# A change to a kernel

A Trainium2 kernel in Tile. Each change is traced through the code before it is run; then its result is given, and at the end why.

## The inputs

From the reference program:

~~~python
D_MODEL = 1024
BATCH = 1
SEQ = 256
DEPTH = 2
CTX_LEN = 256
GRID_W = 64
HEAD_DIM = 64
A_Q_HEADS = 6
A_KV_HEADS = 2
F_GROUPS = 4
F_GROUP_CH = 64
C_Q_HEADS = 6
C_KV_HEADS = 2
WINDOW = 128
Q_BLOCK = 128
ROPE_THETA = 10000.0
AXIS_ROT = HEAD_DIM // 2
D_FF = -(-8 * D_MODEL // (3 * 256)) * 256
NORM_EPS = 1e-6
NEG_INF = -1e30
Q_A_W = A_Q_HEADS * HEAD_DIM
KV_A_W = A_KV_HEADS * HEAD_DIM
F_W = F_GROUPS * F_GROUP_CH
Q_C_W = C_Q_HEADS * HEAD_DIM
KV_C_W = C_KV_HEADS * HEAD_DIM
IN_WIDTH = Q_A_W + 2 * KV_A_W + F_W + Q_C_W + 2 * KV_C_W
MIX_WIDTH = Q_A_W + F_W + Q_C_W
RMS_EPS = 1e-6
N_BRANCH = 3
A_HEADS = 6
A_WIDTH = A_HEADS * HEAD_DIM
A_BLOCK = 256
A_TOPK = 3
A_QCHUNK = 32
B_HEADS = 6
B_WIDTH = B_HEADS * HEAD_DIM
B_KV_DIM = HEAD_DIM
B_TOPK = 256
B_IDX_HEADS = 4
B_IDX_DIM = HEAD_DIM
B_QCHUNK = 128
C_GROUPS = ((128, 1), (512, 4), (2048, 16))
C_SLOTS = 4
C_HEADS = C_SLOTS * len(C_GROUPS)
C_WIDTH = C_SLOTS * HEAD_DIM
C_BLOCK = 128
def setup_inputs(seed=0):
    out = dict(first_inputs(seed))
    for name, value in second_inputs(seed + 1).items():
        if name != "x":
            out[name + "_2"] = value
    return out
def setup_inputs(seed=0):
    import zlib
    import numpy as np
    out = dict(_drawn_inputs(seed))
    spreads = {}
    factors = {'b_ada': 2.869,
     'g_mix': 3.531,
     'q_norm': 8.0,
     'k_norm': 8.0,
     'sink': 8.0,
     'norm_g_2': 3.952,
     'final_norm_g_2': 2.824}
    for name, (base, spread) in spreads.items():
        noise = np.random.default_rng([zlib.crc32(name.encode()), seed]).standard_normal(out[name].shape)
        drawn = base * np.exp(spread * noise) if base else spread * noise
        out[name] = jnp.asarray(drawn.astype(out[name].dtype))
    for name, factor in factors.items():
        out[name] = (out[name] * factor).astype(out[name].dtype)
    return out
~~~

## The kernel

This version passes the check below. Parts that the changes do not touch are left out, as marked.

~~~python
from contextlib import ExitStack, contextmanager
import numpy as np
import concourse.bass as bass
import concourse.tile as tile
from concourse import mybir
F32 = mybir.dt.float32
BF16 = mybir.dt.bfloat16
F32R = mybir.dt.float32r
I32 = mybir.dt.int32
AF = mybir.ActivationFunctionType
ALU = mybir.AluOpType
AX = mybir.AxisListType
PSUM = bass.MemoryType.PSUM
NOSYNC = mybir.DependencyInfo(mybir.DependencyClass.NoSync, mybir.DependencyReason.DATA)
P = 128
KT = 8
D = 1024
FT = 22
RAW = 2048
BIG = -1e31
EPS = 1e-6
FF_GROUPS = (8, 8, 6)
OUT_A = 3
def out_groups(kt):
    s = RAW // (kt * P) if kt > 3 else 4
    return [(m, min(m + s, KT)) for m in range(0, KT, s)]
MIX_COLS = np.concatenate([np.arange(384, 512), np.arange(1280, 1408), np.arange(512, 640), np.arange(1408, 1536),
                           np.arange(0, 384), np.arange(640, 768), np.arange(768, 896), np.arange(896, 1280)])
def _off2():
    w = (384,) * 4 + (384, 64, 64, 384, 256, 64, 4, 768, 768, 768, 256, 3072)
    return [0] + [int(v) for v in np.cumsum(w)]
O2 = _off2()
def _r(i, a=0, b=None):
    return np.arange(O2[i] + a, O2[i + 1] if b is None else O2[i] + b)
def in2_chunks():
    ch = [np.concatenate([_r(8), _r(9), _r(5), _r(6), _r(10)]), _r(4), _r(1), _r(0), _r(2)]
    for pr in range(2):
        for i in (12, 11, 13):
            ch.append(np.concatenate([_r(i, 256 * g + 128 * pr, 256 * g + 128 * pr + 128) for g in range(3)]))
    ch += [np.concatenate([_r(7), _r(3, 0, 128)]), np.concatenate([_r(3, 128, 384), _r(14)])]
    mg = np.concatenate([_r(15, D * g + P * m, D * g + P * m + P) for m in range(KT) for g in range(3)])
    return ch, [mg[384 * m:384 * m + 384] for m in range(KT)]
IN2_W = [len(c) for c in in2_chunks()[0]]
def lay(w):
    k, n = w.shape
    return np.ascontiguousarray(w.reshape(k // P, P, n).transpose(1, 0, 2)).reshape(P, -1)
def lay_pieces(pieces):
    out, i = [], 0
    while i < len(pieces):
        j, n = i, 0
        while j < len(pieces) and n + pieces[j].shape[1] <= RAW:
            n += pieces[j].shape[1]
            j += 1
        out.append(np.concatenate(pieces[i:j], 1).reshape(-1))
        i = j
    return np.concatenate(out)
def lay_rows(w, cols):
    w = w[:, cols]
    return lay_pieces([lay(w[2 * P * i:2 * P * i + 2 * P]) for i in range(len(w) // (2 * P))])
def lay_cols(w, cols):
    w = w[:, cols]
    return lay_pieces([lay(w[:, c:c + P]) for c in range(0, w.shape[1], P)])
def _swap_sign(c, s):
    cc = np.concatenate([c, c], -1)
    ss = np.concatenate([-s, s], -1)
    t = lambda v: v.reshape(2, P, 64).transpose(1, 0, 2).reshape(P, -1)
    return t(cc), t(ss)
def constants():
# ... lines 69 to 71 left out
    col = np.tile(np.arange(64, dtype=f), 4)
# ... lines 73 to 88 left out
    cc = np.kron(np.eye(2), np.cos(b)) / 8
    sc = -np.kron(np.eye(2), np.sin(b)) / 8
    one = np.concatenate([cs, cc, sc, c1, s1], 1).astype(f)
# ... lines 92 to 100 left out
    return np.eye(P, dtype=f), one, win, two
# ... lines 102 to 105 left out
    ident, one, win, two = constants()
# ... lines 107 to 140 left out
class Weights:
    def __init__(self, b, src, off, sizes):
# ... lines 143 to 145 left out
        while i < len(sizes):
# ... lines 147 to 150 left out
            raw = b.wp.tile([P, RAW], F32, tag="raw", name="raw", bufs=b.raw_bufs)
# ... lines 152 to 154 left out
            for m in sizes[i:j]:
                hi, lo = [b.wp.tile([P, 1024], F32R, tag=t, name=t, bufs=b.w_bufs) for t in ("whi", "wlo")]
# ... lines 157 to 166 left out
    def __init__(self, b, src, off, w, n=KT // 2):
        self.w = w
        super().__init__(b, src, off, [2 * w] * n)
    def get(self, k):
        hi, lo = self.parts[k // 2]
        s = slice(k % 2 * self.w, (k % 2 + 1) * self.w)
        return hi[:, s], lo[:, s]
class WCols(Weights):
    def __init__(self, b, src, off, kt, n):
        super().__init__(b, src, off, [kt * P] * n)
    def get(self, m, k):
        hi, lo = self.parts[m]
        return hi[:, k * P:k * P + P], lo[:, k * P:k * P + P]
def ranked(key):
    def wrap(f):
        def g(self, *a, **k):
            off = self.rank[key]
            self.tc.cur_priority -= off
            r = f(self, *a, **k)
            self.tc.cur_priority += off
            return r
        return g
    return wrap
class Build:
# ... lines 191 to 201 left out
    ada_gap = (), ((1, 10), (1, 11))
    ada_ffn = {1: ((0, 11),), 2: ((0, 10),), 4: ((1, 0),), 6: ((1, 1),), 8: ((1, 3),), 9: ((1, 2),)}, {}
    rank = {"weights": 100, "weigh": -200, "qk": -200, "rope": -300, "hd2": -300, "rows": -60, "together": 3000}
    def __init__(self, ctx, tc, d, out):
        self.tc, self.nc, self.d, self.out = tc, tc.nc, d, out
        nc = self.nc
        self.cp = ctx.enter_context(tc.tile_pool(name="cp", bufs=1))
        self.wp = ctx.enter_context(tc.tile_pool(name="wp", bufs=1))
        self.sp = ctx.enter_context(tc.tile_pool(name="sp", bufs=2))
        self.ps = ctx.enter_context(tc.tile_pool(name="ps", bufs=1, space=PSUM))
# ... lines 212 to 214 left out
        self.ident = self.cp.tile([P, P], F32, name="ident")
        nc.sync.dma_start(self.ident, d["ident"])
        self.ident_r = self.cp.tile([P, P], F32R, name="ident_r")
        nc.scalar.copy(self.ident_r, self.ident)
        self.ones = self.cp.tile([P, 1], F32, name="ones")
        nc.vector.memset(self.ones, 1.0)
        self.vec = self.cp.tile([P, 2 * 64 + 32], F32, name="vec")
    def bank(self, tag, dt=F32):
        if tag == "mm" and "mx" in self.phase_banks:
            self.turn += 1
            tag = "mx" if self.turn % 3 == 0 else tag
        pool, n = (self.ps, self.banks[tag]) if tag in self.banks else (self.pp, self.phase_banks[tag])
        return pool.tile([P, 512], dt, tag=tag, name=tag, bufs=n)
    def phase(self, banks):
        self.end_phase()
        self.phase_banks = banks
        self.phases += 1
        self.pp_cm = ExitStack()
        self.pp = self.pp_cm.enter_context(self.tc.tile_pool(name=f"ps{self.phases}", bufs=1, space=PSUM, reuse_waits="tile"))
    def end_phase(self):
        if self.pp is not None:
            self.pp_cm.close()
            self.pp = None
    @contextmanager
    def together(self, after):
        def add(ins):
            for a in todo:
                self.tc.add_manual_dep(getattr(ins, "ins", ins), getattr(a, "ins", a).name, NOSYNC, reason="one after the other")
            todo.clear()
        todo = list(after)
        self.tc.cur_priority -= self.rank["together"]
        yield add
        self.tc.cur_priority += self.rank["together"]
    def link(self, ins):
        if self.linked is not None:
            if self.linked:
                self.tc.add_manual_dep(getattr(ins, "ins", ins), self.linked[-1], NOSYNC, reason="in turn")
            self.linked.append(getattr(ins, "ins", ins).name)
    def mm3(self, out, lhs, rhs, start, stop):
        nc = self.nc
        self.link(nc.tensor.matmul(out, lhs[0], rhs[0], start=start, stop=False))
        self.link(nc.tensor.matmul(out, lhs[0], rhs[1], start=False, stop=False))
        self.link(nc.tensor.matmul(out, lhs[1], rhs[0], start=False, stop=stop))
    def rsqrt(self, v, n, name):
        nc = self.nc
        y = self.sp.tile([P, 32], F32, tag="rs_y", name=name, bufs=4)[:, :n]
        t = self.sp.tile([P, 32], F32, tag="rs_t", name=name + "_t", bufs=2)[:, :n]
        nc.vector.tensor_scalar(y.bitcast(I32), v.bitcast(I32), 1, None, op0=ALU.logical_shift_right)
        nc.vector.tensor_scalar(y.bitcast(I32), y.bitcast(I32), -1.0, float(0x5F376800), op0=ALU.mult, op1=ALU.add)
        for _ in range(3):
            nc.vector.tensor_tensor(t, y, y, op=ALU.mult)
            nc.vector.scalar_tensor_tensor(t, t, -0.5, v, op0=ALU.mult, op1=ALU.mult)
            nc.vector.scalar_tensor_tensor(y, t, 1.5, y, op0=ALU.add, op1=ALU.mult)
        return y
    def sum_cols(self, acc, n, ps=None):
        ps = self.bank("tr") if ps is None else ps
        for j in range(n):
            self.link(self.nc.tensor.matmul(ps[:, j:j + 1], acc[:, j * P:(j + 1) * P], self.ones, start=True, stop=True))
        return ps[:, :n]
    def mean_eps(self, ps, n, width, name):
        v = self.sp.tile([P, 32], F32, tag="ms", name=name, bufs=4)[:, :n]
        self.nc.vector.tensor_scalar(v, ps, 1.0 / width, EPS, op0=ALU.mult, op1=ALU.add)
        return v
    def spread(self, r, n):
        ps = self.bank("tr")
        for j in range(n):
            self.link(self.nc.tensor.transpose(ps[:, j * P:(j + 1) * P], r[:, j:j + 1].to_broadcast([P, P]), self.ident))
        return ps[:, :n * P]
    def half(self, k, i):
        return [a[:, i * 256:i * 256 + 256] for a in self.U[k]]
    def square_sum(self, acc, k, streams, scale=None):
        nc = self.nc
        c = slice(streams[0] * 256, streams[-1] * 256 + 256)
        sq = acc if k == 0 else self.np.tile([P, 512], F32, tag="sq", name="sq", bufs=2)
        for s in streams:
            o = sq[:, s * 256:s * 256 + 256]
            if scale is None:
                nc.scalar.activation(o, self.xs[s][:, k], AF.Square)
            else:
                nc.scalar.activation(o, self.xs[s][:, k], AF.Square, scale=scale)
        if k:
            nc.vector.tensor_tensor(acc[:, c], acc[:, c], sq[:, c], op=ALU.add)
    def proj(self, ch, m, acts, c, tag="mm", ps=None):
        ps = self.bank(tag) if ps is None else ps
        c = slice(0, c) if isinstance(c, int) else c
        kt = len(acts)
        for k in range(kt):
            hi, lo = acts[k]
            self.mm3(ps[:, c], ch.get(m, k), (hi[:, c], lo[:, c]), k == 0, k == kt - 1)
        return ps
    def proj_t(self, ch, acts, tiles=(0, 1), tags=("mm", "mm")):
        ps = [self.bank(tag) for tag in tags[:len(tiles)]]
        for i in range(KT // 2):
            for j, t in enumerate(tiles):
                for k in (2 * i, 2 * i + 1):
                    hi, lo = acts[k]
                    s = slice(t * P, (t + 1) * P)
                    self.mm3(ps[j][:, :ch.w], (hi[:, s], lo[:, s]), ch.get(k), k == 0, k == KT - 1)
        return ps
    @ranked("rope")
    def rope(self, raw, cos, sin, h, name):
        nc = self.nc
        t1 = self.ap.tile([P, 384], F32, tag="t1", name=name + "1", bufs=2)[:, :h * 64]
        t2 = self.ap.tile([P, 384], F32, tag="t2", name=name + "2", bufs=1)[:, :h * 64]
        v = lambda a: a.rearrange("p (h d) -> p h d", d=64)
        w = lambda a: a.rearrange("p (h two d) -> p h two d", two=2, d=32)
        if cos.shape[-1] == 64 and len(cos.shape) == 2:
            c = cos[:, None, :].to_broadcast([P, h, 64])
            s = sin.rearrange("p (two d) -> p two d", two=2)[:, None].to_broadcast([P, h, 2, 32])
        else:
            c = cos
            s = sin.rearrange("p h (two d) -> p h two d", two=2)
        nc.gpsimd.tensor_tensor(w(t2), w(raw)[:, :, ::-1, :], s, op=ALU.mult)
        nc.vector.tensor_tensor(v(t1), v(raw), c, op=ALU.mult)
        nc.vector.tensor_tensor(t1, t1, t2, op=ALU.add)
        return t1
    @ranked("qk")
    def to_qt(self, q, h, dst):
        nc = self.nc
        qs = self.ap.tile([P, 6, P], F32R, tag="qs", name="qs", bufs=1)
        v = q.rearrange("p (h d) -> p h d", d=64)
        nc.scalar.copy(qs[:, :h, 0:64], v)
        nc.vector.tensor_tensor(qs[:, :h, 64:128], v, qs[:, :h, 0:64].bitcast(F32), op=ALU.subtract)
        for h0 in range(0, h, 4):
            n = min(4, h - h0)
            ps = self.bank("tq", F32R)
            for j in range(n):
                nc.tensor.transpose(ps[:, j * P:(j + 1) * P], qs[:, h0 + j, :], self.ident_r)
            src = ps[:, :n * P].bitcast(F32).rearrange("p (h t) -> p h t", t=P)
            nc.scalar.copy(dst[:, h0:h0 + n, :], src)
    @ranked("qk")
    def to_kt(self, k, h, dsts, t):
        nc = self.nc
        ks = self.ap.tile([P, 6, P], F32R, tag="qs", name="ks", bufs=1)
        v = k.rearrange("p (h d) -> p h d", d=64)
        nc.scalar.copy(ks[:, :h, 64:128], v)
        nc.vector.tensor_tensor(ks[:, :h, 0:64], v, ks[:, :h, 64:128].bitcast(F32), op=ALU.subtract)
        h0 = 0
        for dst in dsts:
            n = min(dst.shape[1], h - h0)
            ps = self.bank("tq", F32R)
            for j in range(n):
                nc.tensor.transpose(ps[:, j * P:(j + 1) * P], ks[:, h0 + j, :], self.ident_r)
            src = ps[:, :n * P].bitcast(F32).rearrange("p (h t) -> p h t", t=P)
            c = slice(t * P, (t + 1) * P)
            nc.scalar.copy(dst[:, :n, 0, c], src)
            nc.scalar.copy(dst[0:64, :n, 1, c], src[64:128])
            nc.vector.tensor_copy(dst[64:128, :n, 1, c], src[0:64])
            h0 += n
    def ada_chunk(self, l, c, tag="mm"):
        raws, loads = self.ada_load(l, c, self.wp, "raw", self.raw_bufs)
        ps = self.bank(tag)
        with self.together(loads) as add:
            for i in (1, 0):
                for ins in self.ada_half(ps, raws, i, 1):
                    add(ins)
        self.tc.cur_priority -= self.rank["rows"]
        self.ada_columns(l, c, ps, self.b1, 1)
        self.tc.cur_priority += self.rank["rows"]
    def ada_load(self, l, c, pool, tag, bufs):
        raws, loads = [], []
        for i in range(2):
            off = (l * 12 + c) * P * 4096 + i * P * RAW
            raws.append(pool.tile([P, RAW], F32, tag=tag, name=tag, bufs=bufs))
            loads.append(self.nc.sync.dma_start(raws[i], self.d["w_ada"][off:off + P * RAW].rearrange("(p f) -> p f", p=P)))
        return raws, loads
    def ada_half(self, ps, raws, i, first=0):
        made = []
        for g in range(4):
            made.append(self.nc.tensor.matmul(ps[32 * g:32 * g + 32, :], self.s32[:, 4 * i + g, :], raws[i][:, 512 * g:512 * g + 512],
                                              start=i == first, stop=i != first))
            self.link(made[-1])
        return made
    def ada_columns(self, l, c, ps, pool, bufs):
        nc = self.nc
        rows = pool.tile([P, 512], F32, tag="rows", name="rows", bufs=bufs)
        nc.scalar.copy(rows, ps)
        for j in range(4):
            self.link(nc.tensor.transpose(ps[:, j * P:(j + 1) * P], rows[:, j * P:(j + 1) * P], self.ident))
        dst = self.mod[l][:, c * 4:c * 4 + 4, :]
        b = self.vec[:, l * 64 + c * 4:l * 64 + c * 4 + 4]
        nc.vector.tensor_reduce(dst, ps.rearrange("p (j g a) -> p j a g", j=4, g=4)[:, :, 0:2, :], axis=AX.X, op=ALU.add)
        nc.vector.tensor_tensor(dst, dst, b[:, :, None].to_broadcast([P, 4, 2]), op=ALU.add)
    def gain(self, l, which, ks=range(KT)):
        a, n = ks[0], len(ks)
        j = 8 + 24 * which + a
        g = self.vec[:, l * 64 + 48 + 8 * which + a:l * 64 + 48 + 8 * which + a + n]
        self.nc.vector.scalar_tensor_tensor(self.gm[l, which][:, a:a + n], self.mod[l][:, j:j + n, :], 1.0,
                                            g[:, :, None].to_broadcast([P, n, 2]), op0=ALU.add, op1=ALU.mult)
    def norm_row(self, s):
        rb = self.acc[:, s * 256:s * 256 + 256]
        v = self.mean_eps(self.sum_cols(rb, 2), 2, D, "ms")
        self.nc.scalar.copy(rb, self.spread(self.rsqrt(v, 2, "rn"), 2))
        return rb
    def modulate(self, out, rb, l, which, s, ks=range(KT)):
        nc = self.nc
        c = slice(s * 256, s * 256 + 256)
        gm, jsh = self.gm[l, which], 3 * which
        for k in ks:
            hi, lo = out[k]
            t = self.np.tile([P, 256], F32, tag="nt", name="nt", bufs=self.nt_bufs)
            sh = self.mod[l][:, jsh * 8 + k, s:s + 1]
            nc.vector.scalar_tensor_tensor(t, self.xs[s][:, k], gm[:, k, s:s + 1], rb, op0=ALU.mult, op1=ALU.mult)
            nc.scalar.activation(hi[:, c], t, AF.Identity, bias=sh, scale=1.0)
            nc.vector.scalar_tensor_tensor(lo[:, c], t, sh, hi[:, c].bitcast(F32), op0=ALU.add, op1=ALU.subtract)
    def parts(self, pool, tag, n=KT):
        return [[pool.tile([P, 512], F32R, tag=tag + a, name=tag + a, bufs=KT) for a in "hl"] for _ in range(n)]
    def head_rms(self, raws, h, c0):
        nc = self.nc
        n = len(raws) * h
        ss = self.sp.tile([P, 32], F32, tag="hss", name="hss", bufs=2)[:, :n]
        for i, raw in enumerate(raws):
            sq = self.ap.tile([P, 384], F32, tag="t2", name="hsq", bufs=1)[:, :h * 64]
            nc.scalar.activation(sq, raw[:, c0:c0 + h * 64], AF.Square)
            nc.vector.reduce_sum(ss[:, i * h:(i + 1) * h], sq.rearrange("p (h d) -> p h d", d=64), axis=AX.X)
        return self.rsqrt(self.mean_eps(ss, n, 64, "hms"), n, "hr")
    def scale_heads(self, x, r, h):
        v = x.rearrange("p (h d) -> p h d", d=64)
        self.nc.vector.tensor_tensor(v, v, r[:, :, None].to_broadcast([P, h, 64]), op=ALU.mult)
    def gain_heads(self, x, g, h):
        v = x.rearrange("p (h d) -> p h d", d=64)
        self.nc.vector.tensor_tensor(v, v, g[:, None, :].to_broadcast([P, h, 64]), op=ALU.mult)
    def evac_raw(self, ps, w):
        raw = self.ap.tile([P, 512], F32, tag="raw1", name="raw1", bufs=4)
        self.nc.scalar.copy(raw[:, :w], ps[:, :w])
        return raw
    def fourier(self, raws, c0, o, col):
        nc = self.nc
        ps = self.bank("sc")
        for k in range(2):
            nc.tensor.matmul(ps, raws[k][:, c0:c0 + P], self.dft[:, k, :], start=k == 0, stop=k == 1)
        ab = self.ap.tile([P, 2, 512], F32, tag="p", name="ab", bufs=self.p_bufs)[:, 0, :]
        nc.scalar.copy(ab, ps)
        p2 = self.bank("sc")
        nc.tensor.matmul(p2[:, :256], self.cc, ab[:, :256], start=True, stop=False)
        nc.tensor.matmul(p2[:, :256], self.sc, ab[:, 256:], start=False, stop=True)
        nc.scalar.copy(o[0][:, col:col + 256], p2[:, :256])
        nc.vector.tensor_tensor(o[1][:, col:col + 256], p2[:, :256], o[0][:, col:col + 256].bitcast(F32), op=ALU.subtract)
    def weights1(self, kind, s, h):
# ... lines 454 to 458 left out
        p = self.ap.tile([P, 2, 512], F32, tag="p", name="p", bufs=self.p_bufs)
        nm = self.sp.tile([P, 2], F32, tag="nm", name="nm", bufs=3)
        S = None
        for qt in range(2):
            if s == 0 or qt == 0:
                S = self.bank("sc")
            o = S[:, :w] if s == 0 else S[:, qt * 256:qt * 256 + 256]
            q = self.qt[kind, 2 * s + qt][:, h, :]
            c = slice(k0 * P, k0 * P + w)
            nc.tensor.matmul(o, q, self.kt[:, kv, 0, c], start=True, stop=False)
            nc.tensor.matmul(o, q, self.kt[:, kv, 1, c], start=False, stop=True)
            mask = self.wmask[:, qt, :] if kind and s == 0 else self.zero.to_broadcast([P, w])
            self.masked_min(p[:, qt, :w], o, mask, nm[:, qt:qt + 1])
        if kind:
            nc.vector.tensor_scalar(nm, nm, self.nsink[:, h:h + 1], None, op0=ALU.min)
        sm = self.sp.tile([P, 2], F32, tag="sm", name="sm", bufs=3)
# ... lines 475 to 477 left out
        if kind:
            es = self.sp.tile([P, 2], F32, tag="es", name="es", bufs=2)
            nc.scalar.activation(es, nm, AF.Exp, bias=self.sink[:, h:h + 1], scale=1.0)
            nc.vector.tensor_tensor(sm, sm, es, op=ALU.add)
        nc.vector.reciprocal(sm, sm)
        for qt in range(2):
            nc.vector.tensor_scalar(p[:, qt, :w], p[:, qt, :w], sm[:, qt:qt + 1], None, op0=ALU.mult)
        return p
    def heads1(self, kind, s, o):
# ... lines 487 to 489 left out
        for pr in range(3):
# ... lines 491 to 493 left out
            for b in range(nk // 2):
                pts = []
                for i in range(2):
# ... lines 497 to 501 left out
                    pt = self.ap.tile([P, 512], F32, tag="pt1", name="pt1", bufs=self.pt_bufs)
# ... lines 503 to 514 left out
    def mixer1(self, l, h, o, first):
        nc, d = self.nc, self.d
        full = l == 0
        tiles = range(4) if full else range(2)
        base = l * 3 * P * 4096
        if first is None:
            first = self.proj_t(WRows(self, d["w_in"], base, 512), h, (2, 3, 0, 1), self.first_tags)
        self.kt = self.ap.tile([P, 4, 2, 512], F32R, name="kt")
        self.v = [self.ap.tile([P, 256], F32, name=f"v{t}") for t in range(4)]
        raws = [None] * 4
        for t, ps in zip((2, 3, 0, 1), first):
            raws[t] = self.evac_raw(ps, 256)
            nc.scalar.copy(self.v[t], ps[:, 256:])
        for s in (1, 0):
            r = self.head_rms(raws[2 * s:2 * s + 2], 2, 0)
            for i in range(2):
                t = 2 * s + i
                ka = raws[t][:, :128]
                self.scale_heads(ka, r[:, 2 * i:2 * i + 2], 2)
                k = raws[t][:, :256]
                if s == 0:
                    k = self.rope(k, self.tkc[:, i], self.tks[:, i], 4, "rk")
                else:
                    self.gain_heads(ka, self.gk, 2)
                self.to_kt(k, 4, [self.kt], t)
        self.qt = {}
        for kind in range(2):
            ch = WRows(self, d["w_in"], base + (1 + kind) * P * 4096, 512)
            q0, f0 = (128, 0) if kind else (0, 384)
            for s in range(2 if full else 1):
                raws = [self.evac_raw(self.proj_t(ch, h, (2 * s + i,))[0], 512) for i in range(2)]
                if not kind:
                    r = self.head_rms(raws, 6, 0)
                for i in range(2):
                    q = raws[i][:, q0:q0 + 384]
                    if not kind:
                        self.scale_heads(q, r[:, 6 * i:6 * i + 6], 6)
                    if s == 0:
                        c, sn = (self.rc[:, i], self.rs[:, i]) if kind else (self.tqc[:, i], self.tqs[:, i])
                        q = self.rope(q, c, sn, 6, "rq")
                    elif not kind:
                        self.gain_heads(q, self.gq, 6)
                    dst = self.ap.tile([P, 6, P], F32R, tag="qt", name="qt", bufs=5)
                    self.to_qt(q, 6, dst)
                    self.qt[kind, 2 * s + i] = dst
                self.fourier(raws, f0, o[3 + kind], s * 256)
            for a in self.ada_mid[l] if kind else ():
                self.ada_chunk(*a)
            for s in range(2 if full else 1):
                self.heads1(kind, s, o)
    def out_first(self, l, i, o):
        both = (0, 1) if l == 0 else (0,)
        m0, m1 = out_groups(OUT_A)[i]
        ch = WCols(self, self.d["w_out"], l * D * D + m0 * P * P * OUT_A, OUT_A, m1 - m0)
        for m in range(m0, m1):
            self.residual(self.proj(ch, m - m0, o[:OUT_A], 256 * len(both)), m, 2, l, both)
    def residual(self, ps, m, gt, l, streams):
        for s in streams:
            c = slice(s * 256, s * 256 + 256)
            self.nc.vector.scalar_tensor_tensor(self.xs[s][:, m], ps[:, c], self.mod[l][:, gt * 8 + m, s:s + 1],
                                                self.xs[s][:, m], op0=ALU.mult, op1=ALU.add)
    def load_norms(self, l):
        nc = self.nc
        row = self.b1.tile([P, 134], F32, tag="row", name="row", bufs=1)
# ... lines 579 to 581 left out
        self.nsink = self.b1.tile([P, 6], F32, tag="nsink", name="nsink", bufs=2)
        nc.vector.tensor_scalar(self.nsink, self.sink, -1.0, None, op0=ALU.mult)
        sw = lambda a: a.rearrange("p (two d) -> p two d", two=2)
        tq = self.b1.tile([P, 2, 2, 64], F32, tag="tq", name="tq", bufs=1)
        tk = self.b1.tile([P, 2, 2, 4, 64], F32, tag="tk", name="tk", bufs=1)
# ... lines 587 to 595 left out
    def block1(self, ctx):
        nc, d, tc = self.nc, self.d, self.tc
        b1 = ctx.enter_context(tc.tile_pool(name="b1", bufs=1))
        self.b1 = b1
        ct = self.b1.tile([P, KT, 2], F32, name="ct")
        nc.sync.dma_start(ct.rearrange("p a b -> p (a b)"), d["cT"])
        self.xs = [self.cp.tile([P, KT, 256], F32, name="xs"), b1.tile([P, KT, 256], F32, name="cs")]
        sil = self.b1.tile([P, KT, 2], F32, name="sil")
        nc.scalar.activation(sil, ct, AF.Silu)
        self.s32 = self.b1.tile([P, KT, 32], F32, name="s32")
        nc.vector.memset(self.s32, 0.0)
        nc.vector.tensor_copy(self.s32[:, :, 0:2], sil)
        self.mod = [self.b1.tile([P, 48, 2], F32, name=f"mod{l}") for l in range(2)]
        c1 = b1.tile([P, C1_W], F32, name="c1")
        wm = b1.tile([P, 1024], BF16, name="wm")
        self.wmask = wm.rearrange("p (a b) -> p a b", a=2)
        self.zero = b1.tile([P, 1], F32, name="zero")
        nc.vector.memset(self.zero, 0.0)
        self.dft = c1[:, 0:1024].rearrange("p (a b) -> p a b", a=2)
        self.cc, self.sc = c1[:, 1024:1152], c1[:, 1152:1280]
        self.rc = c1[:, 1280:1408].rearrange("p (a b) -> p a b", a=2)
        self.rs = c1[:, 1408:1536].rearrange("p (a b) -> p a b", a=2)
        self.acc = self.cp.tile([P, 512], F32, name="acc")
        self.acc2 = self.cp.tile([P, 256], F32, name="acc2")
        self.gm = {(l, w): b1.tile([P, KT, 2], F32, name=f"gain{l}{w}") for l in range(2) for w in range(2)}
        self.g12 = self.cp.tile([P, KT], F32, name="g12")
        self.phase(self.att_banks)
        norm = ExitStack()
        self.np = norm.enter_context(tc.tile_pool(name="norm0", bufs=1, reuse_waits="tile"))
# ... lines 625 to 637 left out
        for s in (1, 0):
            sq = self.np.tile([P, KT, 256], F32, tag="sq0", name="sq0", bufs=2)
# ... lines 640 to 655 left out
        for l in range(2):
# ... lines 657 to 660 left out
            if l == 0:
                ps = [self.bank(tag) for tag in self.half_tags]
                for a in range(4):
# ... lines 664 to 667 left out
                    for j, t in enumerate((2, 3, 0, 1)):
# ... lines 669 to 671 left out
                        if (a, j) in ((0, 0), (0, 2)):
                            c = 3 - j
                            pm[c] = self.bank("mm")
                            for i in range(2):
                                self.ada_half(pm[c], first[c], i)
# ... lines 677 to 679 left out
                nc.sync.dma_start(c1, d["c1"])
                nc.gpsimd.dma_start(wm, d["wm"])
                self.load_norms(l)
            else:
# ... lines 684 to 691 left out
            with tc.tile_pool(name=f"att{l}", bufs=1, reuse_waits="tile") as self.ap:
                o = self.parts(self.cp, "H")
                self.mixer1(l, h, o, ps)
            for a in self.ada_att[l]:
                if isinstance(a, int):
                    self.out_first(l, a, o)
                else:
                    self.ada_chunk(*a)
            self.phase(self.lin_banks)
            norm = ExitStack()
            self.np = norm.enter_context(tc.tile_pool(name=f"norm{l + 1}", bufs=1, reuse_waits="tile"))
            with tc.tile_pool(name=f"ffn{l}", bufs=1, reuse_waits="tile") as fp:
                h = self.parts(fp, "F")
                for st in apart:
                    kt = KT - OUT_A
                    for m0, m1 in out_groups(kt):
                        ch = WCols(self, d["w_out"], l * D * D + D * P * OUT_A + m0 * P * P * kt, kt, m1 - m0)
                        for m in range(m0, m1):
                            self.residual(self.proj(ch, m - m0, o[OUT_A:], tok(st), "dn"), m, 2, l, st)
                            self.square_sum(self.acc, m, st)
                    if st == apart[0]:
                        self.gain(l, 1)
                    self.modulate(h, self.norm_row(st[0]), l, 1, st[0])
                    for a in self.ada_gap[l]:
                        self.ada_chunk(*a)
                f0 = 0
                dn = l * FT * P * 1024
                for gi, g in enumerate(FF_GROUPS):
                    acts = []
                    for f in range(f0, f0 + g, 2):
                        for a in self.ada_ffn[l].get(f // 2, ()):
                            self.ada_chunk(*a, tag="dn")
                        ch = WCols(self, d["w_gu"], (l * 11 + f // 2) * P * 4096, KT, 4)
                        ps = [self.bank(tag) for tag in ("mm", "g") * 2]
                        if f == 0:
                            for st in apart:
                                for j in range(4):
                                    self.proj(ch, j, h, tok(st), ps=ps[j])
                        for j in range(2):
# ... lines 731 to 735 left out
                            a = fp.tile([P, 512], F32, tag="fa", name="fa", bufs=2)[:, :n]
                            nc.scalar.activation(a, pg[:, :n], AF.Silu)
                            nc.vector.tensor_tensor(a, a, pu[:, :n], op=ALU.mult)
                            hi, lo = self.parts(self.cp, "H", 1)[0]
                            nc.scalar.copy(hi[:, :n], a)
                            nc.vector.tensor_tensor(lo[:, :n], a, hi[:, :n].bitcast(F32), op=ALU.subtract)
                            acts.append((hi, lo))
# ... lines 743 to 746 left out
                    for st in (apart if gi == 2 else [both]):
                        off = dn
                        for c in range(2):
                            ch = WCols(self, d["w_dn"], off, g, 4)
                            off = ch.off
                            for j in range(4):
# ... lines 753 to 756 left out
                                if gi == 2:
                                    self.square_sum(self.acc, m, st)
                                    if l == 1:
                                        self.square_sum(self.acc2, m, st, scale=self.vec[:, 128 + m:129 + m])
# ... lines 761 to 767 left out
    def row_stats(self, acc, first):
        nc = self.nc
        r1 = None
        if first is None:
            r = self.rsqrt(self.mean_eps(self.sum_cols(acc, 2), 2, D, "ms2"), 2, "rr")
        else:
            v = self.sp.tile([P, 32], F32, tag="ms", name="ms3", bufs=4)[:, :4]
            t = self.sp.tile([P, 32], F32, tag="ms", name="ms4", bufs=4)[:, :2]
            nc.vector.tensor_scalar(v[:, 0:2], self.sum_cols(first, 2), 1.0 / D, EPS, op0=ALU.mult, op1=ALU.add)
            nc.vector.tensor_scalar(t, v[:, 0:2], EPS, None, op0=ALU.mult)
            nc.vector.scalar_tensor_tensor(v[:, 2:4], self.sum_cols(acc, 2), 1.0 / D, t, op0=ALU.mult, op1=ALU.add)
            r = self.rsqrt(v, 4, "r4")
            r1, r = r[:, 0:2], r[:, 2:4]
        rr = self.b2.tile([P, 2], F32, tag="rr", name="rr", bufs=2)
        nc.vector.tensor_copy(rr, r)
        rb = self.b2.tile([P, 256], F32, tag="rb", name="rb", bufs=2)
        nc.scalar.copy(rb, self.spread(rr, 2))
        return rr, rb, r1
    def split_scaled(self, x, g, parts):
        nc = self.nc
        hi, lo = parts
        if g is None:
            nc.scalar.copy(hi, x)
            nc.vector.tensor_tensor(lo, x, hi.bitcast(F32), op=ALU.subtract)
        else:
            nc.scalar.activation(hi, x, AF.Copy, scale=g)
            nc.vector.scalar_tensor_tensor(lo, x, g, hi.bitcast(F32), op0=ALU.mult, op1=ALU.subtract)
        return hi, lo
    def evac2(self, ps, w, rr, t):
        raw = self.ap.tile([P, 452], F32, tag="raw2", name="raw2", bufs=self.raw2_bufs)
        self.nc.scalar.activation(raw[:, :w], ps[:, :w], AF.Copy, scale=rr[:, t:t + 1])
        return raw
    def values_of(self, ps, c, h, rr, t):
        v = self.ap.tile([P, 6, 64], F32, tag="v2", name="v", bufs=self.v2_bufs)[:, :h, :]
        self.nc.scalar.activation(v, ps[:, c:c + h * 64].rearrange("p (h d) -> p h d", d=64), AF.Copy, scale=rr[:, t:t + 1])
        return v
    def chunk2(self, l, c):
        off = l * sum(IN2_W) * D + sum(IN2_W[:c]) * D
        if c < 11:
            return WRows(self, self.d["w_in2"], off, IN2_W[c])
        return WCols(self, self.d["w_in2"], off, KT, IN2_W[c] // P)
    def new_qt(self):
        return self.ap.tile([P, 6, P], F32R, tag="qt2", name="qt2", bufs=self.qt2_bufs)
    def new_kt(self, n):
        kt = [self.ap.tile([P, 3, 2, 256], F32R, tag="kt2", name="kt2", bufs=self.kt_bufs) for _ in range(0, n, 3)]
        return [kt[h // 3][:, h % 3] for h in range(n)], kt
    def scores(self, out, q, kt):
        self.nc.tensor.matmul(out, q, kt[:, 0, :], start=True, stop=False)
        self.nc.tensor.matmul(out, q, kt[:, 1, :], start=False, stop=True)
    def masked_min(self, out, S, mask, nm):
        self.nc.vector.tensor_tensor_reduce(out=out, in0=S, in1=mask, op0=ALU.add, op1=ALU.min, scale=-0.125,
                                            scalar=3e38, accum_out=nm)
    @ranked("weigh")
    def weigh(self, pv, ps, vs, first, last):
        nc = self.nc
        pts = []
        for p0, p1 in ps:
            t = self.bank("tr")
            nc.tensor.transpose(t[:, 0:P], p0, self.ident)
            for j in range(2):
                nc.tensor.transpose(t[:, (j + 1) * P:(j + 2) * P], p1[:, j * P:(j + 1) * P], self.ident)
            pt = self.ap.tile([P, 384], F32, tag="pt2", name="pt2", bufs=self.pt2_bufs)
            pts.append((pt, nc.scalar.copy(pt, t[:, :384])))
        with self.together([x for _, x in pts]) as f:
# ... lines 832 to 834 left out
    def softmax2(self, nm, outs):
        nc = self.nc
        sm = self.stat("sm")
        for t, p in enumerate(outs):
            nc.scalar.activation(p, p, AF.Exp, bias=nm[:, t:t + 1], scale=-1.0, accum_out=sm[:, t:t + 1])
        nc.vector.reciprocal(sm, sm)
        for t, p in enumerate(outs):
            nc.vector.tensor_scalar(p, p, sm[:, t:t + 1], None, op0=ALU.mult)
    def stat(self, name):
        return self.sp.tile([P, 2], F32, tag=name, name=name, bufs=3)
    @ranked("hd2")
    def head2(self, q, kt, masks):
        nc = self.nc
        S = self.bank("sc")
        for t in range(2):
            self.scores(S[:, t * 256:t * 256 + 256], q[t], kt)
        p = self.ap.tile([P, 1152], F32, tag="p3", name="p2", bufs=self.p3_bufs)[:, :384]
        nm = self.stat("nm")
        self.masked_min(p[:, :P], S[:, :P], masks[0], nm[:, 0:1])
        self.masked_min(p[:, P:], S[:, 256:512], masks[1], nm[:, 1:2])
        self.softmax2(nm, (p[:, :P], p[:, P:]))
        return p[:, :P], p[:, P:]
    def slot2(self, qs, kts):
        nc = self.nc
        p = self.ap.tile([P, 1152], F32, tag="p3", name="p3", bufs=self.p3_bufs)
# ... lines 860 to 862 left out
        for t in range(2):
            S = self.bank("sc")
# ... lines 865 to 871 left out
        S = self.bank("sc")
# ... lines 873 to 879 left out
    def index_mask(self, S4, iw, t):
        nc = self.nc
        n = P * (t + 1)
        acc = self.ap.tile([P, 256], F32, tag="y32", name="ix", bufs=1)[:, :n]
        for h in range(4):
            r = self.ap.tile([P, 384], F32, tag="t1", name="ir", bufs=2)[:, :n]
# ... lines 886 to 891 left out
        nc.vector.tensor_tensor(acc, acc, cm, op=ALU.add)
        for _ in range(8):
            m8 = self.sp.tile([P, 8], F32, tag="m8", name="m8", bufs=2)
# ... lines 895 to 897 left out
        sel = self.ap.tile([P, 256], F32, tag=f"sel{t}", name=f"sel{t}", bufs=1)[:, :n]
        nc.vector.tensor_tensor(sel, acc, cm, op=ALU.add)
        return sel
    def gated(self, o, gate, parts):
        nc = self.nc
        y = self.ap.tile([P, 256], F32, tag="y32", name="y32", bufs=1)
        nc.vector.tensor_tensor(y, o, gate, op=ALU.mult)
        return self.split_scaled(y, None, parts)
    def queries(self, l, c, u, rr):
        ch, out = self.chunk2(l, c), []
        for t, ps in enumerate(self.proj_t(ch, u)):
            raw = self.evac2(ps, 384, rr, t)
            out.append(self.new_qt())
            self.to_qt(self.rope(raw[:, :384], self.rc2[:, t], self.rs2[:, t], 6, "rq"), 6, out[-1])
        return out
    def keys(self, l, c, u, rr):
        ch, (out, kt) = self.chunk2(l, c), self.new_kt(6)
        for t, ps in enumerate(self.proj_t(ch, u)):
            raw = self.evac2(ps, 384, rr, t)
            self.to_kt(self.rope(raw[:, :384], self.rc2[:, t], self.rs2[:, t], 6, "rk"), 6, kt, t)
        return out
    def values(self, l, c, u, rr):
        ch = self.chunk2(l, c)
        return [self.values_of(ps, 0, 6, rr, t) for t, ps in enumerate(self.proj_t(ch, u))]
    def branch_gates(self, l, c, u, rb):
        nc = self.nc
        ch, out = self.chunk2(l, c), []
        for j in range(4):
            ps = self.proj(ch, j, u, 256)
            g = self.b2.tile([P, 256], F32, tag="gv", name="gv", bufs=1)
            w = self.b2.tile([P, 256], F32, tag="gw", name="gw", bufs=6)
            nc.vector.tensor_tensor(g, ps[:, :256], rb, op=ALU.mult)
            nc.scalar.activation(w, g, AF.Tanh, scale=0.5)
            nc.vector.scalar_tensor_tensor(w, w, 1.0, g, op0=ALU.add, op1=ALU.mult)
            out.append(w)
        return out
    def layer2(self, l, u, rr, rb):
        nc, d = self.nc, self.d
        y = [self.half(k, l) for k in range(KT)]
        o_t = lambda: self.ap.tile([P, 256], F32, tag="o2", name="o2", bufs=3)
# ... lines 938 to 940 left out
        for t, ps in enumerate(self.proj_t(ch, u)):
            raw = self.evac2(ps, 452, rr, t)
            vb.append(self.values_of(ps, 384, 1, rr, t))
            iw = self.sp.tile([P, 4], F32, tag="iw", name="iw", bufs=2)
# ... lines 945 to 953 left out
        for t in range(2):
            S4 = []
            for h in range(0, 4, 2):
                S = self.bank("sc")
# ... lines 958 to 995 left out
    def merge2(self, l, u, rb, y, pool):
        nc, d = self.nc, self.d
        merged = []
        for m in range(KT):
            mg = []
            ch = WCols(self, d["w_mix"], (l * 8 + m) * P * 4096, KT, 4)
            for j in range(3):
                ps = self.proj(ch, j, u, 256)
                g = self.b2.tile([P, 256], F32, tag="mg", name="mg", bufs=self.mg_bufs)
# ... lines 1005 to 1007 left out
            acc = pool.tile([P, 256], F32, tag="bm", name="bm", bufs=2)
            for b, (k0, k1) in enumerate(((0, 3), (3, 6), (6, 8))):
# ... lines 1010 to 1012 left out
                o = acc if b == 0 else pool.tile([P, 256], F32, tag="bt", name="bt", bufs=2)
# ... lines 1014 to 1016 left out
            merged.append(self.split_scaled(acc, None, [pool.tile([P, 256], F32R, tag=t, name=t, bufs=KT) for t in ("mh", "ml")]))
        return merged
    def block2(self, ctx):
        nc, d, tc = self.nc, self.d, self.tc
        vg = lambda j, k: self.vec[:, 128 + 8 * j + k:129 + 8 * j + k]
        b2 = self.b2 = self.np = ctx.enter_context(tc.tile_pool(name="b2", bufs=1, reuse_waits="tile"))
        x = self.xs[0]
        u = [self.half(k, 1) for k in range(KT)]
        rr, rb, r1 = self.row_stats(self.acc2, self.acc[:, :256])
# ... lines 1026 to 1028 left out
        c2 = b2.tile([P, 256], F32, name="c2")
# ... lines 1030 to 1032 left out
        mk = b2.tile([P, 1408], BF16, name="mk")
# ... lines 1034 to 1037 left out
        for l in range(2):
            with tc.tile_pool(name=f"att2{l}", bufs=1, reuse_waits="tile") as self.ap:
# ... lines 1040 to 1044 left out
            mp = mrg.enter_context(tc.tile_pool(name=f"mrg{l}", bufs=1, reuse_waits="tile"))
# ... lines 1046 to 1062 left out
        rb = self.spread(r, 2)
        for k in range(KT):
            f = b2.tile([P, 256], F32, tag="mg", name="fin", bufs=self.mg_bufs)
            nc.vector.scalar_tensor_tensor(f, x[:, k], vg(3, k), rb, op0=ALU.mult, op1=ALU.mult)
            nc.sync.dma_start(self.out[:, k * 256:(k + 1) * 256], f)
def program(tc, d, out):
    with ExitStack() as ctx:
        b = Build(ctx, tc, d, out)
        with ExitStack() as c1:
            b.block1(c1)
        with ExitStack() as c2:
            b.block2(c2)
            b.end_phase()
def kernel(**inputs):
# ... lines 1077 to 1080 left out
    for name, a in prepare(inputs).items():
        a = np.ascontiguousarray(a)
        arrays[f"in_{name}_dram"] = a
        aps[name] = nc.dram_tensor(f"in_{name}_dram", a.shape, mybir.dt.from_np(a.dtype), kind="ExternalInput").ap()
    out = nc.dram_tensor("out_0_dram", (P, KT * 256), F32, kind="ExternalOutput").ap()
# ... lines 1086 to 1091 left out
~~~

## The check

Each version is built for the chip and then run in the instruction-level simulator with its race detector on. The run must end, and the outputs must be finite and agree with the reference within bounds. A version can fail by a data race, a semaphore race, a deadlock, NaN or inf, wrong values, a read of memory that it has not written, or a refusal by the build. The simulator fills memory that was never written with NaN and refuses most reads of bytes that still belong to an earlier tile. Tile gives a tile its slot at its first write; tiles of one tag take their slots in the order in which the code first writes them, while other ready work may be reordered; a deadlock over slots is found when the kernel is built.

## Change 1, to the kernel above

~~~diff
--- before.py
+++ after.py
@@ -255,12 +255,19 @@
         self.link(nc.tensor.matmul(out, lhs[0], rhs[0], start=start, stop=False))
         self.link(nc.tensor.matmul(out, lhs[0], rhs[1], start=False, stop=False))
         self.link(nc.tensor.matmul(out, lhs[1], rhs[0], start=False, stop=stop))
-    def rsqrt(self, v, n, name):
+    def rsqrt(self, v, n, name, aside=False):
         nc = self.nc
         y = self.sp.tile([P, 32], F32, tag="rs_y", name=name, bufs=4)[:, :n]
         t = self.sp.tile([P, 32], F32, tag="rs_t", name=name + "_t", bufs=2)[:, :n]
         nc.vector.tensor_scalar(y.bitcast(I32), v.bitcast(I32), 1, None, op0=ALU.logical_shift_right)
         nc.vector.tensor_scalar(y.bitcast(I32), y.bitcast(I32), -1.0, float(0x5F376800), op0=ALU.mult, op1=ALU.add)
+        if aside:
+            for _ in range(3):
+                nc.gpsimd.tensor_tensor(t, y, y, op=ALU.mult)
+                nc.gpsimd.tensor_tensor(t, t, v, op=ALU.mult)
+                nc.gpsimd.tensor_scalar(t, t, -0.5, 1.5, op0=ALU.mult, op1=ALU.add)
+                nc.gpsimd.tensor_tensor(y, y, t, op=ALU.mult)
+            return y
         for _ in range(3):
             nc.vector.tensor_tensor(t, y, y, op=ALU.mult)
             nc.vector.scalar_tensor_tensor(t, t, -0.5, v, op0=ALU.mult, op1=ALU.mult)
@@ -269,7 +276,8 @@
     def sum_cols(self, acc, n, ps=None):
         ps = self.bank("tr") if ps is None else ps
         for j in range(n):
-            self.link(self.nc.tensor.matmul(ps[:, j:j + 1], acc[:, j * P:(j + 1) * P], self.ones, start=True, stop=True))
+            self.summed = self.nc.tensor.matmul(ps[:, j:j + 1], acc[:, j * P:(j + 1) * P], self.ones, start=True, stop=True)
+            self.link(self.summed)
         return ps[:, :n]
     def mean_eps(self, ps, n, width, name):
         v = self.sp.tile([P, 32], F32, tag="ms", name=name, bufs=4)[:, :n]
@@ -278,7 +286,8 @@
     def spread(self, r, n):
         ps = self.bank("tr")
         for j in range(n):
-            self.link(self.nc.tensor.transpose(ps[:, j * P:(j + 1) * P], r[:, j:j + 1].to_broadcast([P, P]), self.ident))
+            self.turned = self.nc.tensor.transpose(ps[:, j * P:(j + 1) * P], r[:, j:j + 1].to_broadcast([P, P]), self.ident)
+            self.link(self.turned)
         return ps[:, :n * P]
     def half(self, k, i):
         return [a[:, i * 256:i * 256 + 256] for a in self.U[k]]
@@ -361,10 +370,10 @@
             nc.scalar.copy(dst[0:64, :n, 1, c], src[64:128])
             nc.vector.tensor_copy(dst[64:128, :n, 1, c], src[0:64])
             h0 += n
-    def ada_chunk(self, l, c, tag="mm"):
+    def ada_chunk(self, l, c, tag="mm", after=()):
         raws, loads = self.ada_load(l, c, self.wp, "raw", self.raw_bufs)
         ps = self.bank(tag)
-        with self.together(loads) as add:
+        with self.together(loads + list(after)) as add:
             for i in (1, 0):
                 for ins in self.ada_half(ps, raws, i, 1):
                     add(ins)
@@ -404,7 +413,7 @@
     def norm_row(self, s):
         rb = self.acc[:, s * 256:s * 256 + 256]
         v = self.mean_eps(self.sum_cols(rb, 2), 2, D, "ms")
-        self.nc.scalar.copy(rb, self.spread(self.rsqrt(v, 2, "rn"), 2))
+        self.nc.scalar.copy(rb, self.spread(self.rsqrt(v, 2, "rn", True), 2))
         return rb
     def modulate(self, out, rb, l, which, s, ks=range(KT)):
         nc = self.nc
@@ -427,7 +436,7 @@
             sq = self.ap.tile([P, 384], F32, tag="t2", name="hsq", bufs=1)[:, :h * 64]
             nc.scalar.activation(sq, raw[:, c0:c0 + h * 64], AF.Square)
             nc.vector.reduce_sum(ss[:, i * h:(i + 1) * h], sq.rearrange("p (h d) -> p h d", d=64), axis=AX.X)
-        return self.rsqrt(self.mean_eps(ss, n, 64, "hms"), n, "hr")
+        return self.rsqrt(self.mean_eps(ss, n, 64, "hms"), n, "hr", True)
     def scale_heads(self, x, r, h):
         v = x.rearrange("p (h d) -> p h d", d=64)
         self.nc.vector.tensor_tensor(v, v, r[:, :, None].to_broadcast([P, h, 64]), op=ALU.mult)
@@ -712,8 +721,8 @@
                     if st == apart[0]:
                         self.gain(l, 1)
                     self.modulate(h, self.norm_row(st[0]), l, 1, st[0])
-                    for a in self.ada_gap[l]:
-                        self.ada_chunk(*a)
+                    for a, behind in zip(self.ada_gap[l], (self.summed, self.turned)):
+                        self.ada_chunk(*a, after=[behind])
                 f0 = 0
                 dn = l * FT * P * 1024
                 for gi, g in enumerate(FF_GROUPS):
@@ -769,14 +778,14 @@
         nc = self.nc
         r1 = None
         if first is None:
-            r = self.rsqrt(self.mean_eps(self.sum_cols(acc, 2), 2, D, "ms2"), 2, "rr")
+            r = self.rsqrt(self.mean_eps(self.sum_cols(acc, 2), 2, D, "ms2"), 2, "rr", True)
         else:
             v = self.sp.tile([P, 32], F32, tag="ms", name="ms3", bufs=4)[:, :4]
             t = self.sp.tile([P, 32], F32, tag="ms", name="ms4", bufs=4)[:, :2]
             nc.vector.tensor_scalar(v[:, 0:2], self.sum_cols(first, 2), 1.0 / D, EPS, op0=ALU.mult, op1=ALU.add)
             nc.vector.tensor_scalar(t, v[:, 0:2], EPS, None, op0=ALU.mult)
             nc.vector.scalar_tensor_tensor(v[:, 2:4], self.sum_cols(acc, 2), 1.0 / D, t, op0=ALU.mult, op1=ALU.add)
-            r = self.rsqrt(v, 4, "r4")
+            r = self.rsqrt(v, 4, "r4", True)
             r1, r = r[:, 0:2], r[:, 2:4]
         rr = self.b2.tile([P, 2], F32, tag="rr", name="rr", bufs=2)
         nc.vector.tensor_copy(rr, r)
~~~

### Trace

1. The diff, hunk by hunk.
 - `rsqrt` gains `aside=False`. When it is true, three rounds of four `nc.gpsimd` instructions replace the three `nc.vector` instructions per round, on the same `y` (tag `rs_y`, 4 slots), `t` (tag `rs_t`, 2 slots) and `v`.
 - `sum_cols` stores its last matmul in `self.summed` and still links it.
 - `spread` stores its last transpose in `self.turned` and still links it.
 - `ada_chunk` gains `after=()`, appended to the loads given to `together`.
 - `norm_row`, `head_rms` and both branches of `row_stats` pass `True`.
 - The `ada_gap` loop zips its chunks with `(self.summed, self.turned)`.
 - No tile, tag, bank or shape is added.

2. Operands of the GpSimd rounds. The Trainium skill's PSUM page states that GpSimd cannot touch PSUM, so each operand's memory must be settled. `y` and `t` come from `self.sp`, opened without `space=`, so they are in SBUF. `v` has these sources: `mean_eps` returns a tile `self.sp.tile([P, 32], F32, tag="ms"...)`; the `r4` branch uses `v` with tag `ms`, also from `self.sp`. The PSUM output of `sum_cols` is read only by `nc.vector.tensor_scalar` in `mean_eps` or by `nc.vector.tensor_scalar` and `nc.vector.scalar_tensor_tensor` in `row_stats`, and `head_rms` feeds `ss` from `sp`. All GpSimd operands are therefore F32 SBUF, 128 partitions, starting at partition 0, with n = 2, 4 or 12 columns out of 32. The operations are plain mult and add with float immediates, and `rope` already runs `nc.gpsimd.tensor_tensor` with mult. Nothing is reduced or narrowed.

3. Arithmetic, one round. Old: t = y·y; t = (t·−0.5)·v; y = (t+1.5)·y. New: t = y·y; t = t·v; t = t·(−0.5)+1.5; y = y·t. Multiplication by −0.5 is exact outside the subnormal range, so the value before the add is the same, and the add and last product follow in the same order. Example with v = 4 and y = 0.49: y² = 0.2401, times 4 = 0.9604, times −0.5 plus 1.5 = 1.0198, y = 0.4997. Round two brings y to about 0.5, and round three holds it. The first and last trips are alike. Could an intermediate overflow where the old one did not? y²·v is near 1 from the first guess onward, so the missing −0.5 in the middle makes no difference. Convergence is intact.

4. First reads and in-place use. Before the GpSimd loop, `y.bitcast(I32)` is written twice by VectorE over the same `[:, :n]`, and the loop's first instruction reads those n columns as F32. `t` is first written by `nc.gpsimd.tensor_tensor(t, y, y, ...)` over n columns and read only there. `v` is completely written: 2 columns for `ms`, 12 or 4 for `hms`, and columns 0:2 and then 2:4 for `r4` before the call. Thus no unwritten byte is read. Outputs that coincide with an input do so element for element, with no shifted overlap.

5. Is the handover between engines ordered? VectorE writes `y`, GpSimd reads and rewrites it, and then PE (`spread`), VectorE (`scale_heads`, `nc.vector.tensor_copy(rr, r)`) or another consumer reads it. All are ordinary tile accesses outside any critical section, so Tile generates the semaphores. Consecutive Pool instructions deserve a check: the Trainium skill's GPSIMD page warns that the eight cores are not held together between instructions when one reads partitions another core wrote. Here each instruction reads the same partitions it writes, so core k consumes its own 16 partitions, and Tile tracks the tile dependence besides. VectorE work beside these may block on the shared port, which costs time only.

6. Slots of `rs_y`, `rs_t`, `ms`. Each `y` is still first written by VectorE, in code order. `t` is now first written by GpSimd instead of VectorE. Suppose two rsqrt calls follow each other: `rs_t` has 2 slots, and a third call's `t` waits for release of the first, whose accessors all lie in the first call. No later instruction is needed for that release. `y` is held until its consumer, exactly as its lifetime was before. In `mixer1`, `r` from `head_rms` is consumed for i = 0, 1 before the next stream's `head_rms` in code order.

7. Names `summed` and `turned`. For l = 0, `ada_gap[0]` is `()`, and the tuple is evaluated before zip. Do the attributes exist then? `self.modulate(h, self.norm_row(st[0]), ...)` on the line above calls `sum_cols` and `spread`, both with n = 2, so both loops ran and both attributes are set. For l = 1, `((1, 10), (1, 11))` has two entries and the pair has two, so neither chunk is dropped by zip. Chunk 10 gets the summing matmul j = 1; chunk 11 gets the transpose j = 1. `(*a, after=[behind])` unpacks as l = 1, c = 10, with tag `mm`. The assignment of `apart` is left out; each trip refreshes the attributes anyway.

8. The extra edge. `loads + list(after)` is a list of two DMAs and one PE instruction; `add` takes `getattr(a, "ins", a).name`, the same access `link` makes on those matmuls and transposes. After the first ada matmul `todo.clear()` empties it. The edge is NoSync, but does the ada matmul need data from that target? It reads `self.s32` and `raws` and writes its own `mm` bank, so nothing of the target's data is needed. The raw bytes themselves still carry Tile's real dependence on the loads. Order among PE instructions is therefore the only thing the edge supplies.

9. Could that edge close a cycle? Its source, the ada matmul, comes later in the code than its target. For chunk 11: ada matmul → transpose j = 1 → `y` from GpSimd → `v` → sum matmuls → `acc`. That chain takes `tr` banks and `ms`, `rs_y`, `rs_t` slots; none of these is first written or held by an ada chunk. While its first matmul waits, the ada chunk holds two `raw` slots; it takes its `mm` bank only at that matmul, its first write. Do earlier instructions want those? Weights for the `w_out` projections took their `raw` slots earlier in code order; the projections of `o[OUT_A:]` use `dn`, and those in `out_first` use `mm` but come earlier in code order. Later `mm` and `raw` users wait for the chunk, but the chain in question does not depend on them. If `self.linked` is active it too runs in code order, so its edges point the same way. The raised priority of 3000 only picks among ready instructions.

10. Other callers. `ada_chunk` from `mixer1`, `ada_att` and `ada_ffn` keep `after=()`, and `loads + []` equals the old list. Any unseen `rsqrt` call in the omitted lines keeps the vector path by default.

11. Weighing. No fault was met in legality, values, first reads, slots or edges. The riskiest new access is GpSimd reading `v` and `y` straight after VectorE wrote them; it is closed by both being SBUF tiles of `self.sp` under Tile's tracking. The next risk, the ada matmul waiting for `self.turned`, is closed by the `norm_row` call preceding it with no resource in common. The remaining doubt is the omitted lines. The forecast is a pass.

Verdict before the run: it passes the check (chance of passing: 93 in 100).

### Result

The version passed the check. It also gave the right result on a Trainium2 chip.

## Why change 1 passed

A near version was refused by the build:

~~~text
AssertionError: tensor_scalar on nc.gpsimd: op0=logical_shift_right and op1=bypass must each be one of bypass, add, subtract, mult, max, min, is_equal, is_gt, is_ge, is_le, is_lt, the Pool engine's TENSOR_SCALAR op set (neuron-cc: NCC_IXCG966 "Instruction engine check failed (Pool)"; a bit-vector op pair is a Vector-engine-only form there, NCC_IBIR766). not_equal and the bit-vector ops run on nc.vector.tensor_scalar; divide, pow, mod and abs_max on neither engine's tensor_scalar
  line 696, in block1: self.mixer1(l, h, o, ps)
  line 531, in mixer1: r = self.head_rms(raws[2 * s:2 * s + 2], 2, 0)
  line 432, in head_rms: return self.rsqrt(self.mean_eps(ss, n, 64, "hms"), n, "hr", nc.gpsimd)
[cut]
~~~

From that version to this one (the hunks that bear on the fault; 3 others are left out):

~~~diff
--- before.py
+++ after.py
@@ -256,14 +256,21 @@
         self.link(nc.tensor.matmul(out, lhs[0], rhs[1], start=False, stop=False))
         self.link(nc.tensor.matmul(out, lhs[1], rhs[0], start=False, stop=stop))
-    def rsqrt(self, v, n, name, eng=None):
-        eng = eng or self.nc.vector
+    def rsqrt(self, v, n, name, aside=False):
+        nc = self.nc
         y = self.sp.tile([P, 32], F32, tag="rs_y", name=name, bufs=4)[:, :n]
         t = self.sp.tile([P, 32], F32, tag="rs_t", name=name + "_t", bufs=2)[:, :n]
-        eng.tensor_scalar(y.bitcast(I32), v.bitcast(I32), 1, None, op0=ALU.logical_shift_right)
-        eng.tensor_scalar(y.bitcast(I32), y.bitcast(I32), -1.0, float(0x5F376800), op0=ALU.mult, op1=ALU.add)
+        nc.vector.tensor_scalar(y.bitcast(I32), v.bitcast(I32), 1, None, op0=ALU.logical_shift_right)
+        nc.vector.tensor_scalar(y.bitcast(I32), y.bitcast(I32), -1.0, float(0x5F376800), op0=ALU.mult, op1=ALU.add)
+        if aside:
+            for _ in range(3):
+                nc.gpsimd.tensor_tensor(t, y, y, op=ALU.mult)
+                nc.gpsimd.tensor_tensor(t, t, v, op=ALU.mult)
+                nc.gpsimd.tensor_scalar(t, t, -0.5, 1.5, op0=ALU.mult, op1=ALU.add)
+                nc.gpsimd.tensor_tensor(y, y, t, op=ALU.mult)
+            return y
         for _ in range(3):
-            eng.tensor_tensor(t, y, y, op=ALU.mult)
-            eng.scalar_tensor_tensor(t, t, -0.5, v, op0=ALU.mult, op1=ALU.mult)
-            eng.scalar_tensor_tensor(y, t, 1.5, y, op0=ALU.add, op1=ALU.mult)
+            nc.vector.tensor_tensor(t, y, y, op=ALU.mult)
+            nc.vector.scalar_tensor_tensor(t, t, -0.5, v, op0=ALU.mult, op1=ALU.mult)
+            nc.vector.scalar_tensor_tensor(y, t, 1.5, y, op0=ALU.add, op1=ALU.mult)
         return y
     def sum_cols(self, acc, n, ps=None):
@@ -430,5 +437,5 @@
             nc.scalar.activation(sq, raw[:, c0:c0 + h * 64], AF.Square)
             nc.vector.reduce_sum(ss[:, i * h:(i + 1) * h], sq.rearrange("p (h d) -> p h d", d=64), axis=AX.X)
-        return self.rsqrt(self.mean_eps(ss, n, 64, "hms"), n, "hr", nc.gpsimd)
+        return self.rsqrt(self.mean_eps(ss, n, 64, "hms"), n, "hr", True)
     def scale_heads(self, x, r, h):
         v = x.rearrange("p (h d) -> p h d", d=64)
~~~

The easiest place to break is the start of `rsqrt`, whose first instruction is a shift on integer bits: `y.bitcast(I32), v.bitcast(I32), 1, None, op0=ALU.logical_shift_right`.

The near version issued it as `eng.tensor_scalar(...)`, and `head_rms` passed `nc.gpsimd`. The build stopped there, naming `op0=logical_shift_right and op1=bypass` on `nc.gpsimd`, on the path `mixer1`, `head_rms`, `rsqrt`. The rule comes from the message: on the Pool engine both ops of `tensor_scalar` must be among bypass, add, subtract, mult, max, min and the listed comparisons.

The passing version writes `nc.vector.tensor_scalar` for the shift and the integer multiply-add, and enters the `aside` branch only afterwards. The one `nc.gpsimd.tensor_scalar` left there has `op0=ALU.mult, op1=ALU.add`, both in the set. The near version's `scalar_tensor_tensor` on `nc.gpsimd` was not run, because the build stopped first; the new branch uses two-input multiplies and that `tensor_scalar` instead.

The operands are SBUF tiles of `self.sp`, so the skill's ban on GpSimd touching PSUM is kept. Tile orders the handover from VectorE. `self.summed` and `self.turned` are set by `norm_row` before the `ada_gap` loop reads them.

The trace in hindsight. Step 2 carried the legality question and found the GpSimd operations to be "plain mult and add", which is what the message's op set allows. Its precedent was `nc.gpsimd.tensor_tensor` in `rope`, which does not cover `tensor_scalar`, so that part was a guess until this result. No step said why the shift stays on VectorE, the point the near version's refusal shows. Recounted: n is 2, 4 or 12; 0.2401 times 4 is 0.9604, giving 1.0198 and then 0.4997; two chunks meet two targets. Step 9 rested on left-out bank tables and weight loading; the pass settles its doubt about a cycle for this build, and the chip run gave the right result.

To carry over. When elementwise work moves from VectorE to GpSimd, check both ops of each `tensor_scalar` against the Pool engine's op set: a logical shift has to stay on `nc.vector`, while mult and add may move.
